# A change to a kernel

A Trainium2 kernel in Tile. Each change is traced through the code before it is run; then its result is given, and at the end why.

## The inputs

From the reference program:

~~~python
D_MODEL = 1024
BATCH = 1
SEQ = 256
DEPTH = 2
CHUNK = 64
N_META = 16
CONV_WIDTH = 31
POOL_WINDOWS = (2, 4, 8, 16)
N_POOL_GROUPS = len(POOL_WINDOWS)
POOL_GROUP = D_MODEL // N_POOL_GROUPS
D_FF = 2816
N_EXPERTS = 8
TOP_K = 2
D_FF_EXPERT = 3584
N_MIX_A = (DEPTH + 1) // 2
N_MIX_B = DEPTH // 2
N_DENSE = (DEPTH + 1) // 2
N_MOE = DEPTH // 2
RMS_EPS = 1e-6
LN_EPS = 1e-5
kernel_name = "hybrid_conv_pool_moe_encoder"
_drawn_inputs = setup_inputs
def setup_inputs(seed: int = 0) -> dict:
    key = jax.random.key(seed)
    ks = iter(jax.random.split(key, 32))
    D = D_MODEL
    def nrm(shape, fan_in):
        return jax.random.normal(next(ks), shape, jnp.float32) * (fan_in ** -0.5)
    def gain(shape):
        return 1.0 + 0.05 * jax.random.normal(next(ks), shape, jnp.float32)
    def bias(shape):
        return 0.02 * jax.random.normal(next(ks), shape, jnp.float32)
    return {
        "x": jax.random.normal(next(ks), (BATCH, SEQ, D), jnp.float32),
        "meta_tokens": jax.random.normal(next(ks), (N_META, D), jnp.float32),
        "conv_w_pw1": nrm((N_MIX_A, D, 2 * D), D),
        "conv_b_pw1": bias((N_MIX_A, 2 * D)),
        "conv_w_dw": nrm((N_MIX_A, CONV_WIDTH, D), CONV_WIDTH),
        "conv_b_dw": bias((N_MIX_A, D)),
        "conv_ln_g": gain((N_MIX_A, D)),
        "conv_ln_b": bias((N_MIX_A, D)),
        "conv_w_pw2": nrm((N_MIX_A, D, D), D),
        "conv_b_pw2": bias((N_MIX_A, D)),
        "pool_w_group": nrm((N_MIX_B, N_POOL_GROUPS, POOL_GROUP, POOL_GROUP), POOL_GROUP),
        "pool_scale": gain((N_MIX_B, D)),
        "ffn_w_gate": nrm((N_DENSE, D, D_FF), D),
        "ffn_w_up": nrm((N_DENSE, D, D_FF), D),
        "ffn_w_down": nrm((N_DENSE, D_FF, D), D_FF),
        "moe_w_router": nrm((N_MOE, D, N_EXPERTS), D),
        "moe_w_gate": nrm((N_MOE, N_EXPERTS, D, D_FF_EXPERT), D),
        "moe_w_up": nrm((N_MOE, N_EXPERTS, D, D_FF_EXPERT), D),
        "moe_w_down": nrm((N_MOE, N_EXPERTS, D_FF_EXPERT, D), D_FF_EXPERT),
        "mix_norm_g": gain((DEPTH, D)),
        "ffn_norm_g": gain((DEPTH, D)),
        "final_norm_g": gain((D,)),
    }
def setup_inputs(seed=0):
    import zlib
    import numpy as np
    out = dict(_drawn_inputs(seed))
    spreads = {}
    factors = {'conv_ln_b': 3.159}
    for name, (base, spread) in spreads.items():
        noise = np.random.default_rng([zlib.crc32(name.encode()), seed]).standard_normal(out[name].shape)
        drawn = base * np.exp(spread * noise) if base else spread * noise
        out[name] = __import__('jax').numpy.asarray(drawn.astype(out[name].dtype))
    for name, factor in factors.items():
        out[name] = (out[name] * factor).astype(out[name].dtype)
    return out
~~~

## The kernel

This version passes the check below. Parts that the changes do not touch are left out, as marked.

~~~python
import numpy as np
import concourse.bass as bass
import concourse.tile as tile
from concourse import mybir
F32 = mybir.dt.float32
F32R = mybir.dt.float32r
BF16 = mybir.dt.bfloat16
I32 = mybir.dt.int32
U32 = mybir.dt.uint32
AF = mybir.ActivationFunctionType
OP = mybir.AluOpType
PSUM = bass.MemoryType.PSUM
D = 1024
SEQ = 256
META = 16
T = SEQ + META
KC = D // 128
# ... lines 18 to 21 left out
NE = 8
# ... lines 23 to 26 left out
LN_EPS = 1e-5
RAW, RAW_BUFS, MORE_RAW = 2048, 10, (3, 2)
UNIT, W_BUFS = 1024, 4
FIRST_AHEAD, NORM_AFTER, INTERLEAVED = 3, 3, 4
WARM = [18, 18, 16, 14, 20, 48, 106]
PE_TAPS = ((4, 14), (5, TAPS), (6, TAPS), (7, TAPS))
# ... lines 33 to 39 stand in the diff
POOL_AFTER = (2, 4, 6, 7)
COLS = {}
_o = 0
for _n, _w in (("b_pw1", 16), ("w_dw", KC * TAPS), ("b_dw", KC), ("ln_g", KC), ("ln_b", KC),
               ("b_pw2", KC), ("mix_g0", KC), ("mix_g1", KC), ("ffn_g0", KC), ("ffn_g1", KC),
               ("pool_scale", KC), ("w_router", KC * NE)):
    COLS[_n] = slice(_o, _o + _w)
    _o += _w
NSMALL = _o
class Weights:
    def __init__(self, nc, raw_pool, hi_pool, lo_pool, tiles):
        self.nc, self.raw_pool, self.hi_pool, self.lo_pool = nc, raw_pool, hi_pool, lo_pool
        self.tiles, self.units = tiles, []
        for i, (_, sizes, *plain) in enumerate(tiles):
            s = 0
            for j, n in enumerate(sizes):
                self.units.append((i, s, n, j in (plain[0] if plain else ())))
# ... lines 57 to 63 stand in the diff
            self.held = pool
            return
        src, sizes, *_ = self.tiles[self.loaded]
        src = src() if callable(src) else src
        pool = pool or self.raw_pool
        t = pool.tile([128, RAW], F32, name="raw")
        s = 0
        if self.loaded == len(self.tiles) - 1:
            parts = [(n, None) for n in sizes]
        for n, behind in parts or [(sum(sizes), None)]:
            self.nc.sync.dma_start(t[:, s:s + n], src[:, s:s + n])
            if behind:
                behind()
            s += n
        self.raw[self.loaded], self.home[self.loaded] = t, pool
        self.loaded += 1
    def hi(self, upto=None):
        end = len(self.units) if upto is None else min(upto, len(self.units))
        while self.n_hi < end:
            i, s, n, plain = self.units[self.n_hi]
            if not plain and self.room >= self.ahead:
                break
            self.room += not plain
            if plain:
                self.done[self.n_hi] = (self.raw[i][:, s:s + n],)
            else:
                hi = self.hi_pool.tile([128, UNIT], F32R, name="w_hi")
                lo = self.lo_pool.tile([128, UNIT], F32R, name="w_lo")
                self.nc.scalar.copy(hi[:, :n], self.raw[i][:, s:s + n])
                self.done[self.n_hi] = (hi[:, :n], lo[:, :n])
            self.n_hi += 1
    def first(self, n_units, width):
        for j in range(n_units):
# ... lines 97 to 100 left out
            for c in range(0, n, width):
                yield self.raw[i][:, s + c:s + c + width], hi[:, c:c + width], lo[:, c:c + width]
        self.n_hi = self.n_lo = self.room = n_units
        del self.raw[0]
        self.load(self.home[0])
    def lo(self):
        while self.n_lo < self.n_hi:
            i, s, n, plain = self.units[self.n_lo]
            if not plain:
                hi, lo = self.done[self.n_lo]
                self.nc.vector.tensor_sub(lo, self.raw[i][:, s:s + n], hi.bitcast(F32))
            self.n_lo += 1
            if not plain:
                self.read(i)
    def read(self, i):
# ... lines 116 to 122 stand in the diff
            self.load(p)
    def scratch(self):
        return self.held.tile([128, RAW], F32, name="raw")
    def next(self):
        self.used += 1
        assert self.used <= self.n_lo
        return self.done.pop(self.used - 1)
    def release(self, n=1):
        for _ in range(n):
            i, *_, plain = self.units[self.freed]
            self.freed += 1
            if plain:
                self.read(i)
            else:
                self.room -= 1
        self.hi()
def body(tc, xT, w_pw1, w_pw2, w_gu, w_dn, w_pool, m_gate, m_up, m_down, small, moe_g,
# ... lines 140 to 143 left out
    PE, ACT, DVE, POOL = nc.tensor, nc.scalar, nc.vector, nc.gpsimd
    ctx = ExitStack()
    def pool(stack, name, bufs=1, **kw):
        return stack.enter_context(tc.tile_pool(name=name, bufs=bufs, reuse_waits="tile", **kw))
    ctx.enter_context(tc.manual_schedule())
    consts = pool(ctx, "consts")
    raw_pool = pool(ctx, "raw", RAW_BUFS)
    hi_pool = pool(ctx, "whi", W_BUFS)
    lo_pool = pool(ctx, "wlo", W_BUFS)
# ... lines 153 to 183 left out
    expert_at = {}
# ... lines 185 to 197 left out
    W = Weights(nc, raw_pool, hi_pool, lo_pool, tiles)
    load_x(0)
    W.load(parts=[(256, lambda k=k: load_x(k)) for k in (2, 4, 6)] +
           [(256, None), (512, None), (512, None)])
    W.load(parts=[(1024, None)] * 2)
# ... lines 203 to 205 left out
    POOL.iota(diff, pattern=[[1, SEQ]], base=0, channel_multiplier=-1,
              allow_small_or_imprecise_dtypes=True)
    diff_m = dconsts.tile([META, META], F32)
    POOL.iota(diff_m, pattern=[[1, META]], base=META, channel_multiplier=-1,
              allow_small_or_imprecise_dtypes=True)
    slots = consts.tile([128, 128], F32)
    POOL.iota(slots, pattern=[[1, 128]], base=1, channel_multiplier=0,
              allow_small_or_imprecise_dtypes=True)
# ... lines 214 to 226 left out
    ident = iw[0][:, :128]
# ... lines 228 to 233 left out
    twice = consts.tile([128, SMALL_CAP], F32)
# ... lines 235 to 237 left out
    g1 = consts.tile([128, KC], F32)
    def table(func):
        ACT.activation(spare, eps[:, 0:1], func)
    def rsqrt(dst, ms, e, scratch, n, p=128, beside=None):
        ev = RMS_EPS if e == 0 else LN_EPS
        s = scratch.tile([p, n], F32, name="rs_s", bufs=1)
        ACT.activation(s, ms, AF.Sqrt, bias=eps[:p, e:e + 1])
        if beside:
            beside()
        r0 = scratch.tile([p, n], F32, name="rs_r", bufs=1)
        DVE.reciprocal(r0, s)
        t1 = scratch.tile([p, n], F32, name="rs_t", bufs=1)
        DVE.scalar_tensor_tensor(t1, r0, -0.5, r0, op0=OP.mult, op1=OP.mult)
        DVE.scalar_tensor_tensor(t1, ms, ev, t1, op0=OP.add, op1=OP.mult)
        DVE.scalar_tensor_tensor(dst, t1, 1.5, r0, op0=OP.add, op1=OP.mult)
# ... lines 253 to 256 left out
        PE.matmul(ps, lhsT=w[0], rhs=x[0], start=first, stop=False)
        PE.matmul(ps, lhsT=w[0], rhs=x[1], start=False, stop=False)
        PE.matmul(ps, lhsT=w[1], rhs=x[0], start=False, stop=last)
# ... lines 260 to 274 left out
        ps = psum.tile([128, T], F32, name="mm")
# ... lines 276 to 283 left out
    def square(src, **kw):
        sq = tmp.tile([128, T], F32, name="sq", bufs=3)
# ... lines 286 to 293 left out
        PE.matmul(ps, lhsT=mean, rhs=x, start=(n == 0), stop=(n == KC - 1))
    with ExitStack() as cs:
# ... lines 296 to 305 left out
        for (raw, hi, lo), k in zip(W.first(2, 256), range(0, 2 * KC, 2)):
# ... lines 307 to 364 left out
        def evacuate(ps):
            waiting.append(ps)
# ... lines 367 to 387 left out
        W.ahead = FIRST_AHEAD
# ... lines 389 to 414 left out
        while diags:
# ... lines 416 to 436 left out
            if ABOUT in done and not cm:
                cm.append(pstat.tile([128, T], F32, name="cm"))
# ... lines 439 to 480 left out
        ws = [blocks(W.next(), KC) for _ in range(4)]
# ... lines 482 to 518 left out
    with ExitStack() as cs:
# ... lines 520 to 549 left out
        def pool_products(g, between=None):
            wh, wl = blocks(W.next(), 2)
            ps = [ppool.tile([128, 256], F32, name="pt") for _ in range(2)]
            ps.append(ppool.tile([META, 256], F32, name="pm", bufs=1))
# ... lines 554 to 563 left out
        for s in range(2):
# ... lines 565 to 571 left out
            for m in range(KC):
# ... lines 573 to 585 left out
                if s == 1:
                    g = col("mix_g1", m)
                    if last:
                        sq = square(h[:, m])
# ... lines 590 to 605 left out
        scratch = psum.tile([128, T], F32, name="mm")[:, :128]
# ... lines 607 to 610 left out
        yh, yl = (t.rearrange("p k t -> p (k t)")[:, :2 * D].rearrange("p (b d) -> p b d", b=2)
                  for t in (xh, xl))
        def weigh(g, src):
            d = slice(g * 256, g * 256 + 256)
            for b in range(2):
                r, hi, lo = rst[:, b:b + 1], yh[:, b, d], yl[:, b, d]
                ACT.activation(hi, src[b], AF.Copy, scale=r)
                DVE.scalar_tensor_tensor(lo, src[b], r, hi.bitcast(F32), op0=OP.mult,
                                         op1=OP.subtract)
# ... lines 620 to 629 left out
    xth = res.tile([128, 2, D], F32R, name="xth", bufs=1)
    xtl = res.tile([128, 2, D], F32R, name="xtl", bufs=1)
    rc = res.tile([128, 2, NE], F32, name="rc")
    posm = res.tile([128, 2, NE], F32, name="posm")
    posq = res.tile([128, 2, NE], F32, name="posq")
    rcq = res.tile([128, 2, NE, 3], F32, name="rcq")
    facts = res.tile([128, NE, 3], F32, name="facts")
    at = res.tile([128, NE], I32, name="at")
# ... lines 638 to 641 left out
    ids_i = res.tile([128, NE - 1], I32, name="ids_i")
    cnt_i = res.tile([128, 1], I32, name="cnt_i")
    rt = pool(ctx, "rt")
    with ExitStack() as cs:
# ... lines 646 to 689 left out
        def token_squares(i):
            src = feature_part(i)[0]
            to = src if i < 2 else feature_part(1)[0]
# ... lines 693 to 733 left out
        for t in range(2):
            ps = pp[:, t * NE:t * NE + NE]
            PE.matmul(ps, lhsT=upto, rhs=sel[:, t], start=True, stop=(t == 0))
            if t:
                PE.matmul(ps, lhsT=ones, rhs=sel[:, 0], start=False, stop=True)
        DVE.tensor_mul(posm, pp[:, :2 * NE].rearrange("p (t e) -> p t e", t=2), sel)
        token_squares(1)
        pc = tr[0][:, 0, 512 - NE:]
        for t in range(2):
            PE.matmul(pc, lhsT=ones, rhs=sel[:, t], start=(t == 0), stop=(t == 1))
# ... lines 744 to 749 left out
    def factors_of_tokens(beside):
# ... lines 751 to 753 left out
        DVE.tensor_scalar(mst, mst, 1.0 / D, None, op0=OP.mult)
        rsqrt(rst, mst, 0, rt, 2, beside=beside)
# ... lines 756 to 758 left out
        DVE.tensor_mul(dl, dl, rst)
        ACT.activation(ex, dl, AF.Exp)
    n_rest = NE - 1
    X = mybir.AxisListType.X
    def squares_of(scratch, i, n):
        t = scratch[:, 64 + 64 * i:64 + 64 * i + n * n_rest ** 2]
# ... lines 765 to 771 stand in the diff
        DVE.tensor_tensor(cmp, key[:, None, 1:].to_broadcast(shape),
                          key[:, 1:, None].to_broadcast(shape), op=OP.is_ge)
        DVE.reduce_sum(place, cmp, axis=X)
        DVE.memset(place_of[:, 0:1], 0.0)
        DVE.tensor_copy(place_of[:, 1:], place)
        DVE.tensor_tensor(hot, place[:, None, :].to_broadcast(shape),
                          slots[:, :n_rest, None].to_broadcast(shape), op=OP.is_equal)
# ... lines 779 to 784 stand in the diff
                          op0=OP.add)
        DVE.reduce_max(most, counts, axis=X)
        DVE.tensor_copy(cnt_i, most)
    def by_place(dst, src, scratch):
        shape = [128, 2, n_rest, n_rest]
        hot, t = squares_of(scratch, 0, 1), squares_of(scratch, 1, 2)
        DVE.tensor_tensor(t, src[:, :, None, 1:].to_broadcast(shape), hot.to_broadcast(shape),
                          op=OP.mult)
        DVE.reduce_sum(dst[:, :, 1:], t, axis=X)
        DVE.tensor_copy(dst[:, :, 0:1], src[:, :, 0:1])
    def of_tokens():
        for t in range(2):
            DVE.tensor_copy(rcq[:, t, :, 0], rst[:, t:t + 1].to_broadcast([128, NE]))
            DVE.tensor_copy(rcq[:, t, :, 1], token[:, t:t + 1].to_broadcast([128, NE]))
    wt = rt.tile([128, 2, 2], F32, name="wt")
    def weights_of_tokens(scratch):
        den = rt.tile([128, 2], F32, name="den")
        DVE.tensor_scalar(den, ex, 1.0, None, op0=OP.add)
        DVE.reciprocal(wt[:, :, 0], den)
        DVE.tensor_mul(wt[:, :, 1], wt[:, :, 0], ex)
        for t in range(2):
            DVE.tensor_scalar(rc[:, t], oh[:, t, 0], wt[:, t, 0:1], None, op0=OP.mult)
            DVE.scalar_tensor_tensor(rc[:, t], oh[:, t, 1], wt[:, t, 1:2], rc[:, t],
                                     op0=OP.mult, op1=OP.add)
        by_place(rcq[:, :, :, 2], rc, scratch)
    def rows_of_tokens(scratch):
        small, room = (scratch[:, i * NE:(i + 1) * NE] for i in range(2))
        has, row = (scratch[:, 32 + 16 * i:48 + 16 * i].rearrange("p (t e) -> p t e", t=2)
                    for i in range(2))
        t4, t4b = (scratch[:, 64 + 32 * i:96 + 32 * i].rearrange("p (t k e) -> p t k e", t=2, k=2)
                   for i in range(2))
        r4, m4 = (scratch[:, 128 + 4 * i:132 + 4 * i].rearrange("p (t k) -> p t k", t=2)
                  for i in range(2))
        s2, s4 = [128, 2, NE], [128, 2, 2, NE]
        DVE.tensor_scalar(small, place_of, float(BIG), None, op0=OP.is_ge)
        DVE.tensor_scalar(room, small, float(SMALL_CAP - CAP), float(CAP), op0=OP.mult, op1=OP.add)
        DVE.tensor_tensor(has, posm, room[:, None].to_broadcast(s2), op=OP.is_le)
        DVE.tensor_tensor(room, room, place_of, op=OP.mult)
        DVE.scalar_tensor_tensor(room, small, float(BIG * (CAP - SMALL_CAP) - CAP), room,
                                 op0=OP.mult, op1=OP.add)
        DVE.scalar_tensor_tensor(row, posm, -1.0, room[:, None].to_broadcast(s2),
                                 op0=OP.add, op1=OP.add)
        DVE.tensor_scalar(small, place_of, float(BIG - 1), None, op0=OP.not_equal)
        DVE.tensor_tensor(has, has, small[:, None].to_broadcast(s2), op=OP.mult)
        DVE.tensor_tensor(t4, oh, has[:, :, None].to_broadcast(s4), op=OP.mult)
        DVE.reduce_sum(m4, t4, axis=X)
        DVE.tensor_tensor(t4b, t4, row[:, :, None].to_broadcast(s4), op=OP.mult)
        DVE.reduce_sum(r4, t4b, axis=X)
        DVE.tensor_copy(rows_at, r4)
        DVE.tensor_mul(share, wt, m4)
    dense.close()
# ... lines 836 to 843 stand in the diff
            if width < 128:
                to = to.rearrange("p (a s) -> p a s", s=width)
                slot = slot[:, None].to_broadcast([128, 128 // width, width])
            if base:
                DVE.tensor_scalar(to, slot, float(base), own, op0=OP.add, op1=OP.is_equal)
            else:
                DVE.tensor_scalar(to, slot, own, None, op0=OP.is_equal)
    def gathered(ps, P, kk, width):
        for i in range(2):
            n = 0
            for x in (xth, xtl):
                for t in range(2):
                    PE.matmul(ps[:, i * width:(i + 1) * width],
# ... lines 857 to 862 stand in the diff
            PE.transpose(ps[:, i * n:(i + 1) * n], rows[:n, (kk + i) * 128:(kk + i + 1) * 128],
                         ident[:n, :n])
        src = ps[:, :2 * n].rearrange("p (i n) -> p i n", i=2)
        ACT.copy(x[:, :, :n], src)
        if not plain:
            DVE.tensor_sub(x[:, :, n:], src, x[:, :, :n].bitcast(F32))
    class Expert:
        def __init__(self, q, ws, pm):
            self.q, self.ws, self.pm, self.small = q, ws, pm, q >= BIG
            self.of, self.width = ("s", SMALL_CAP) if self.small else ("b", CAP)
            self.r, self.c = facts[:, q, 0:1], facts[:, q, 2:3]
            self.x = {}
        def tile(self, shape, dtype, name, bufs=1):
            return self.ws.tile(shape, dtype, name=name + self.of, bufs=bufs)
        def chunk(self, kk):
            n = self.width
            plain = kk == PLAIN_AT and not self.small
            self.x[kk] = self.tile(*(([128, 2, n], F32) if plain else ([128, 2, 2 * n], F32R)),
                                   "x%d" % kk)
            return self.x[kk], plain
        def assign(self, pos):
            self.P = self.ws.tile([128, 2, 128], F32R, name="P", bufs=2)
            assign(self.P, self.q, 0, self.width, pos)
        def features(self, kk, bank):
            x, plain = self.chunk(kk)
            n = self.width
            gathered(bank, self.P, kk, n)
            for i in range(2):
                g, src = g1[:, kk + i:kk + i + 1], bank[:, i * n:(i + 1) * n]
                ACT.activation(x[:, i, :n], src, AF.Copy, scale=g)
            if not plain:
                for i in range(2):
# ... lines 895 to 913 stand in the diff
        def factored_sums(self):
            self.sums = self.tile([128, SMALL_CAP], F32, "sums")
            DVE.tensor_scalar(self.sums, twice, self.r, None, op0=OP.mult)
        def back(self):
            ps = self.pm.tile([128, 512], F32, name="m")
            for t in range(2):
                PE.transpose(ps[:, t * 128:(t + 1) * 128], self.P[:, t].bitcast(F32), ident)
            last_PT.append(self.tile([128, 256], F32R, "PT"))
            ACT.copy(last_PT[0], ps[:, :256])
    last_PT, own_rows, fetched_rows = [], [], []
    dram = pool(ctx, "rows", space=bass.MemoryType.DRAM)
    x_rows = dram.tile([SEQ, D], F32, name="x_rows")
    y_rows = dram.tile([(BIG - 1) * CAP + (NE - BIG) * SMALL_CAP, D], F32, name="y_rows")
    def keep_rows(py, q, small):
        to, n = own_rows[q % 2], SMALL_CAP if small else CAP
        start = (BIG - 1) * CAP + (q - BIG) * n if small else q * n
        def keep(s):
            dst = to[:n, s * 512:(s + 1) * 512]
# ... lines 932 to 934 left out
        return [lambda: keep(0), lambda: keep(1), lambda: None,
                lambda: nc.scalar.dma_start(y_rows[start:start + n], to[:n])]
    def scatter(py, c, PT, pm, ws):
        y = {}
        def weigh(s, names=("yh", "yl")):
            yh, yl = y[s] = [ws.tile([128, 512], F32R, name=n, bufs=1) for n in names]
            ACT.activation(yh, py[s], AF.Copy, scale=c)
            DVE.scalar_tensor_tensor(yl, py[s], c, yh.bitcast(F32), op0=OP.mult,
                                     op1=OP.subtract)
        def rows(ps, s, ts=(0, 1)):
# ... lines 945 to 949 left out
    with ExitStack() as cs:
        ws = pool(cs, "mw", 2)
        pm = pool(cs, "mpm", 2, space=PSUM)
# ... lines 953 to 955 left out
        side = []
# ... lines 957 to 965 left out
        def project(ps, x, small, mid=None, behind=()):
# ... lines 967 to 999 left out
        def flip_small(gu, e):
            n = SMALL_CAP
            ps = pm.tile([128, 512], F32, name="m")
            for a, t in enumerate(gu):
                for j in range(4):
                    c = (a * 4 + j) * n
                    PE.matmul(ps[:, c:c + n], lhsT=t[:, j * 128:(j + 1) * 128], rhs=e.sums,
                              start=True, stop=True)
            v = ws.tile([128, 4 * n], F32, name="v", tag="ut", bufs=1)
            ACT.activation(v, ps[:, :4 * n], AF.Silu)
            DVE.tensor_mul(v, ps[:, 4 * n:], v)
            t = ws.tile([128, 4, 2 * n], F32R, name="hs", tag="hh", bufs=1)
            split(t[:, :, :n], t[:, :, n:], v.rearrange("p (j c) -> p j c", j=4))
            return t
        def down(py, hT, small, f, mid=None):
            for i in range(8):
                s, j = divmod(i, 4)
                if j % 2 == 0:
                    wh, wl = blocks(W.next(), 2)
                a, *b = [hT[:, j]] if small else flipped(hT, j)
                ps = py[s]
                first, last = f == 0 and j == 0, f == FT - 1 and j == 3
                PE.matmul(ps, lhsT=a, rhs=wh[:, j % 2], start=first, stop=False)
                if b:
                    PE.matmul(ps, lhsT=b[0], rhs=wh[:, j % 2], start=False, stop=False)
                PE.matmul(ps, lhsT=a, rhs=wl[:, j % 2], start=False, stop=last)
                if j % 2:
# ... lines 1027 to 1043 stand in the diff
            def products(ps, xs, src, first, last):
                t = w[:, n_w[0] % 2]
                n_w[0] += 1
                nc.sync.dma_start(t, src)
                for i, a in enumerate(xs):
                    PE.matmul(ps, lhsT=a, rhs=t, start=first and i == 0,
                              stop=last and i == len(xs) - 1)
# ... lines 1051 to 1072 stand in the diff
                        DVE.scalar_tensor_tensor(ht, pu, cr[:, 0:1], ht, op0=OP.mult, op1=OP.mult)
                        flip(ht, hT)
                        for s in range(2):
                            for j in range(4):
                                products(py[s], [t.bitcast(F32) for t in flipped(hT, j)],
                                         tile_of(m_down, q, f, s)[:, j * 512:(j + 1) * 512],
                                         f == 0 and j == 0, f == FT - 1 and j == 3)
                    ps = pm.tile([128, 512], F32, name="m")
                    for t in range(2):
                        PE.transpose(ps[:, t * 128:(t + 1) * 128], P[:, t].bitcast(F32), ident)
# ... lines 1083 to 1094 stand in the diff
        def all_features():
            token_lo(2)
            banks = [p.tile([128, 512], F32, name=n) for p, n in (
                (pm, "m"), (pm, "m"), (pg_pool, "pg"), (pu_pool, "pu"))]
            for kk, bank in zip((0, 6, 2, 4), banks):
                experts[0].features(kk, bank)
# ... lines 1101 to 1133 stand in the diff
            if last:
                W.ahead = LAST_AHEAD
# ... lines 1136 to 1150 stand in the diff
                        tile = res.tile([128, 2, D], F32, name="rows", tag=tag, bufs=1)
# ... lines 1152 to 1161 stand in the diff
                    kept[t, k] = (fetched_rows, own_rows)[k][t]
                    POOL.indirect_dma_start(
                        out=kept[t, k], out_offset=None, in_=y_rows[:, :],
                        in_offset=bass.IndirectOffsetOnAxis(ap=rows_at[:, t, k:k + 1], axis=0))
                def add_kept(t, k):
                    DVE.scalar_tensor_tensor(yacc[:, t], kept[t, k], share[:, t, k:k + 1],
                                             yacc[:, t], op0=OP.mult, op1=OP.add)
                assert not side
                for t in range(2):
                    for k in range(2):
# ... lines 1172 to 1181 stand in the diff
                new = experts[after_of[n_step]]
                behind = [lambda kk=kk, new=new: new.fetched(kk) for kk in range(0, KC, 2)]
            pg = pg_pool.tile([128, 512], F32, name="pg")
            hT = []
            def turn():
                if prev:
                    t, p = prev[0], prev[1]
                    hT.append(flip_small(t, p) if p.small else flip(t, flip_tiles()))
            project(pg, e.x, e.small, turn)
            W.release()
            if e.small:
                ht = [ws.tile([128, 512], F32, name=n, bufs=1) for n in ("ht", "ut")]
                ACT.copy(ht[0], pg)
                if f == 0:
                    e.factored_sums()
            else:
                ht = ws.tile([128, 512], F32, name="ht", bufs=1)
                ACT.activation(ht, pg, AF.Silu, scale=e.r)
            W.lo()
            pu = pu_pool.tile([128, 512], F32, name="pu")
            behind = project(pu, e.x, e.small, None, behind)
            W.release()
            if e.small:
                ACT.copy(ht[1], pu)
            else:
                DVE.scalar_tensor_tensor(ht, pu, e.r, ht, op0=OP.mult, op1=OP.mult)
            W.lo()
            for piece in behind:
                piece()
            if prev:
                _, p, pf = prev
                if pf == 0:
                    py_of[p.of] = sums(p.of)
                py = py_of[p.of]
                if last:
                    last_T = [[t[:, i] for i in range(2)] for t in [
                        ws.tile([128, 2, 256], F32R, name="last_T", tag="x%db" % k, bufs=1)
                        for k in (0, 2)]]
                down(py, hT[0], p.small, pf, (lambda: flip(ht, last_T)) if last else None)
                if pf == FT - 1:
                    side[:0] = keep_rows(py, p.q, p.small)
            prev = ht, e, f
        assert not side
        weigh, rows = scatter(py, experts[BIG - 1].c, last_PT[0], pm, ws)
        sq = ws.tile([128, 2, 2], F32, name="sq", bufs=1)
        r = ws.tile([128, 2], F32, name="r", bufs=1)
        junk = ws.tile([128, 512], F32, name="junk", tag="ht", bufs=1)
        cols = [slice(s * 512, s * 512 + 512) for s in range(2)]
        sums_of = {}
        def put(s):
            sums_of[s] = [p.tile([128, 512], F32, name=n)
                          for p, n in (((pg_pool, "pg"), (pu_pool, "pu")),
                                       ((py_pool, "pys0"), (py_pool, "pys1")))[s]]
            rows(sums_of[s], s)
        def add(s, t):
            y = yacc[:, t, cols[s]]
            DVE.tensor_add(y, sums_of[s][t], y)
# ... lines 1239 to 1247 stand in the diff
                    table(AF.Sqrt)
                wh, wl = blocks(W.next(), 2)
                x = [flipped(last_T, j + i) for i in range(2)]
                for i in range(2):
                    for p in range(2):
                        PE.matmul(py[s], lhsT=x[i][p], rhs=wh[:, i], start=False, stop=False)
                if s and j:
                    put(0)
                for i in range(2):
                    PE.matmul(py[s], lhsT=x[i][0], rhs=wl[:, i], start=False,
                              stop=j == 2 and i == 1)
                beside()
            if s:
                add(0, 0)
                add(0, 1)
# ... lines 1263 to 1285 stand in the diff
    chunks = lambda a: c(a.reshape(-1, 128).T)
    x = np.concatenate([i["meta_tokens"], i["x"][0]], axis=0)
    a = {}
    a["xT"] = c(x.reshape(T, KC, 128).transpose(2, 1, 0))
    w = i["conv_w_pw1"][0].reshape(KC, 128, 2, KC, 128)
# ... lines 1291 to 1293 left out
    w = np.stack([i["ffn_w_gate"][0], i["ffn_w_up"][0]], axis=1).reshape(KC, 128, 2, FC, 128)
# ... lines 1295 to 1312 left out
    a["small"] = c(np.concatenate([parts[n] for n in COLS], axis=1))
    a["moe_g"] = c(i["ffn_norm_g"][1])
# ... lines 1315 to 1328 left out
~~~

## The check

Each version is built for the chip and then run in the instruction-level simulator with its race detector on. The run must end, and the outputs must be finite and agree with the reference within bounds. A version can fail by a data race, a semaphore race, a deadlock, NaN or inf, wrong values, a read of memory that it has not written, or a refusal by the build. The simulator fills memory that was never written with NaN and refuses most reads of bytes that still belong to an earlier tile. Tile gives a tile its slot at its first write; tiles of one tag take their slots in the order in which the code first writes them, while other ready work may be reordered; a deadlock over slots is found when the kernel is built.

## Change 1, to the kernel above

~~~diff
--- before.py
+++ after.py
@@ -33,7 +33,7 @@
 DG, SOONER, SUMS_LAG = 8, 12, 2
 ABOUT = 5
 LINE = 16
-ALONE, SUMS_FROM, QUIET = 6, 3, 3
+ALONE, IDS_AT, COUNT_AT, SUMS_FROM, QUIET = 6, 1, 2, 4, 3
 PLAIN_AT = 6
 BIG, CAP, SMALL_CAP = 5, 128, 64
 LAST_AHEAD, LAST_FLIP, LAST_TABLE = 3, 3, (0, 2)
@@ -57,7 +57,7 @@
                 s += n
         self.left = [len(sizes) for _, sizes, *_ in tiles]
         self.raw, self.home, self.done, self.ahead = {}, {}, {}, W_BUFS
-        self.held, self.room = None, 0
+        self.held, self.once, self.room = None, None, 0
         self.loaded = self.n_hi = self.n_lo = self.used = self.freed = 0
     def load(self, pool=None, parts=None):
         if self.loaded == len(self.tiles):
@@ -116,7 +116,8 @@
         self.left[i] -= 1
         if not self.left[i]:
             del self.raw[i]
-            self.load(self.home[i])
+            if self.home[i] is not self.once:
+                self.load(self.home[i])
     def more(self, pool, stack, i):
         p = pool(stack, "more_raw%d" % i, MORE_RAW[i])
         for _ in range(MORE_RAW[i]):
@@ -765,7 +766,7 @@
         return t.rearrange("p (t q e) -> p t q e", t=n, q=n_rest)
     def places(scratch):
         hot, cmp = (squares_of(scratch, i, 1)[:, 0] for i in range(2))
-        key, place, most = scratch[:, :NE], scratch[:, NE:NE + n_rest], scratch[:, 2 * NE:2 * NE + 1]
+        key, place = scratch[:, :NE], scratch[:, NE:NE + n_rest]
         shape = [128, n_rest, n_rest]
         DVE.scalar_tensor_tensor(key, counts, float(NE), slots[:, :NE], op0=OP.mult,
                                  op1=OP.subtract)
@@ -779,6 +780,10 @@
         DVE.tensor_tensor(cmp, hot, slots[:, None, :n_rest].to_broadcast(shape), op=OP.mult)
         DVE.reduce_sum(place, cmp, axis=X)
         DVE.tensor_copy(ids_i, place)
+    def count_most(scratch):
+        hot, cmp = (squares_of(scratch, i, 1)[:, 0] for i in range(2))
+        most = scratch[:, 0:1]
+        shape = [128, n_rest, n_rest]
         DVE.tensor_tensor(cmp, hot, counts[:, None, 1:].to_broadcast(shape), op=OP.mult)
         DVE.reduce_sum(counts[:, 1:], cmp, axis=X)
         DVE.tensor_scalar(counts[:, BIG:], counts[:, BIG:], float(CAP - SMALL_CAP), None,
@@ -836,8 +841,8 @@
     hs.close()
     cds.close()
     W.more(pool, ctx, 1)
-    yacc = pool(ctx, "yacc").tile([128, 2, D], F32, name="yacc")
-    POOL.memset(yacc, 0.0)
+    W.once = pool(ctx, "once")
+    W.load(W.once)
     def assign(P, q, base, width, pos):
         for t in range(2):
             to, slot, own = P[:, t], slots[:, :width], pos[:, t, q:q + 1]
@@ -857,6 +862,10 @@
                               lhsT=x[:, t, (kk + i) * 128:(kk + i + 1) * 128],
                               rhs=P[:, t, :width], start=(n == 0), stop=(n == 3))
                     n += 1
+    def fetch_rows(rows, q, n):
+        POOL.indirect_dma_start(
+            out=rows[:n], out_offset=None, in_=x_rows[:, :],
+            in_offset=bass.IndirectOffsetOnAxis(ap=at[:n, q:q + 1], axis=0))
     def gathered_rows(x, rows, kk, n, pm, plain):
         ps = pm.tile([128, 512], F32, name="m")
         for i in range(2):
@@ -895,19 +904,17 @@
                     g, src = g1[:, kk + i:kk + i + 1], bank[:, i * n:(i + 1) * n]
                     DVE.scalar_tensor_tensor(x[:, i, n:], src, g, x[:, i, :n].bitcast(F32),
                                              op0=OP.mult, op1=OP.subtract)
-        def factors(self):
-            ps = self.pm.tile([128, 512], F32, name="m")
+        def factors(self, n=3):
+            self.f = self.pm.tile([128, 512], F32, name="m")
             for t in range(2):
-                PE.matmul(ps[:, :3], lhsT=self.P[:, t].bitcast(F32), rhs=rcq[:, t, self.q],
-                          start=(t == 0), stop=(t == 1))
-            DVE.tensor_copy(facts[:, self.q], ps[:, :3])
-            DVE.tensor_copy(at[:, self.q:self.q + 1], ps[:, 1:2])
+                PE.matmul(self.f[:, :n], lhsT=self.P[:, t].bitcast(F32),
+                          rhs=rcq[:, t, self.q, :n], start=(t == 0), stop=(t == 1))
+        def known(self, n=3):
+            DVE.tensor_copy(facts[:, self.q, :n], self.f[:, :n])
+            DVE.tensor_copy(at[:, self.q:self.q + 1], self.f[:, 1:2])
         def fetch(self, rows):
-            n = self.width
             self.rows = rows
-            POOL.indirect_dma_start(
-                out=rows[:n], out_offset=None, in_=x_rows[:, :],
-                in_offset=bass.IndirectOffsetOnAxis(ap=at[:n, self.q:self.q + 1], axis=0))
+            fetch_rows(rows, self.q, self.width)
         def fetched(self, kk):
             x, plain = self.chunk(kk)
             gathered_rows(x, self.rows, kk, self.width, self.pm, plain)
@@ -1027,17 +1034,15 @@
                     if i == LAST_FLIP and mid:
                         mid()
                     beside()
-        def second_groups():
-            count = nc.values_load(cnt_i[0:1, 0:1], min_val=0, max_val=SEQ + CAP - SMALL_CAP,
-                                   skip_runtime_bounds_check_because="a count of the SEQ tokens")
+        def second_groups(count):
             hT = flip_tiles()
-            x = {kk: ws.tile([128, 2, 128], F32, name="x", tag="x%ds" % kk, bufs=1)
-                 for kk in range(0, KC, 2)}
-            w = ws.tile([128, 2, 512], F32, name="w", tag="yh", bufs=1)
-            ht = ws.tile([128, 512], F32, name="ut", bufs=1)
+            tile = raw_pool.tile([128, RAW], F32, name="raw")
+            x = tile[:, :1024].rearrange("p (k s) -> p k s", k=KC)
+            w = tile[:, 1024:].rearrange("p (n c) -> p n c", n=2)
+            ht = ws.tile([128, 512], F32, name="ht", bufs=1)
             cr = ws.tile([128, LINE], F32, name="cr2", bufs=1)[:, :3]
-            PT = hT[0][0][:, :256]
-            P = ws.tile([128, 2, 128], F32R, name="P", bufs=2)
+            P = ws.tile([128, 2, 128], F32R, name="P", bufs=1)
+            PT = ws.tile([128, 256], F32R, name="PT", tag="PTb", bufs=1)
             pg, pu = [p.tile([128, 512], F32, name=n) for p, n in ((pg_pool, "pg"), (pu_pool, "pu"))]
             py = sums("s")
             n_w = [0]
@@ -1051,22 +1056,20 @@
             with tc.If(count > CAP, preferred_fallthrough_block=False):
                 for q in range(NE):
                     assign(P, q, CAP if q < BIG else SMALL_CAP, 128, posq)
-                    for kk in range(0, KC, 2):
-                        ps = pm.tile([128, 512], F32, name="m")
-                        gathered(ps, P, kk, 128)
-                        for i in range(2):
-                            ACT.activation(x[kk][:, i], ps[:, i * 128:(i + 1) * 128], AF.Copy,
-                                           scale=g1[:, kk + i:kk + i + 1])
                     ps = pm.tile([128, 512], F32, name="m")
                     for t in range(2):
                         PE.matmul(ps[:, :3], lhsT=P[:, t].bitcast(F32), rhs=rcq[:, t, q],
                                   start=(t == 0), stop=(t == 1))
                     DVE.tensor_copy(cr, ps[:, :3])
+                    DVE.tensor_copy(at[:, q:q + 1], ps[:, 1:2])
+                    fetch_rows(fetched_rows[0], q, 128)
+                    for kk in range(0, KC, 2):
+                        gathered_rows(x[:, kk:kk + 2], fetched_rows[0], kk, 128, pm, True)
                     for f in range(FT):
                         for src, ps in ((m_gate, pg), (m_up, pu)):
                             for k in range(KC):
                                 p, i = divmod(k, KC // 2)
-                                products(ps, [x[k - k % 2][:, k % 2]],
+                                products(ps, [x[:, k]],
                                          tile_of(src, q, f, p)[:, i * 512:(i + 1) * 512],
                                          k == 0, k == KC - 1)
                         ACT.activation(ht, pg, AF.Silu, scale=cr[:, 0:1])
@@ -1083,12 +1086,13 @@
                     ACT.copy(PT, ps[:, :256])
                     weigh, rows = scatter(py, cr[:, 2:3], PT, pm, ws)
                     for s in range(2):
-                        weigh(s, ("ht", "yl"))
+                        weigh(s)
                         for t in range(2):
                             ps = pm.tile([128, 512], F32, name="m")
                             rows([ps], s, [t])
                             y = yacc[:, t, s * 512:(s + 1) * 512]
                             DVE.tensor_add(y, ps, y)
+                norm_and_store()
         experts = {0: Expert(0, ws, pm)}
         experts[0].assign(posm)
         after_assign()
@@ -1101,33 +1105,33 @@
         factors_of_tokens(all_features)
         exponentials()
         scratch = ws.tile([128, 256], F32, name="scratch", tag="PTb", bufs=1)
-        places(scratch)
-        by_place(posq, posm, scratch)
-        for q in range(1, NE):
-            expert_at[q] = nc.values_load(
-                ids_i[0:1, q - 1:q], engines=(mybir.EngineType.SP,), min_val=1, max_val=NE - 1,
-                skip_runtime_bounds_check_because="each is one of experts 1 to 7")
         of_tokens()
-        weights_of_tokens(scratch)
-        second_groups()
         gain1 = [ws.tile([128, 256], F32, name="gain1", tag="x%ds" % kk, bufs=1)
                  for kk in range(0, KC, 2)]
         for i, t in enumerate(gain1):
-            nc.scalar.dma_start(t, bass.AP(tensor=moe_g.tensor, offset=moe_g.offset + i * 256,
+            nc.gpsimd.dma_start(t, bass.AP(tensor=moe_g.tensor, offset=moe_g.offset + i * 256,
                                            ap=[[0, 128], [1, 256]]))
         table(AF.Silu)
-        side += [experts[0].factors, lambda: rows_of_tokens(scratch),
-                 lambda: DVE.tensor_add(twice, ident[:, :64], ident[:, 64:128])]
+        side += [lambda: experts[0].factors(2),
+                 lambda: (experts[0].known(2), places(scratch)),
+                 lambda: (count_most(scratch), by_place(posq, posm, scratch)),
+                 lambda: (weights_of_tokens(scratch),
+                          DVE.tensor_add(twice, ident[:, :64], ident[:, 64:128]))]
+        before = lambda: None
         for q in range(1, NE):
             e = experts[q] = Expert(q, ws, pm)
-            side += [lambda e=e: e.assign(posq), e.factors]
+            side += [lambda e=e, before=before: (before(), e.assign(posq)), e.factors]
+            before = e.known
             if q == BIG - 1:
                 side.append(e.back)
+        side.append(before)
         after_of = {ALONE - 1: BIG}
         for n_step, (q, f) in enumerate(steps):
             if f == FT - 1 and q + 1 not in (BIG, NE):
                 after_of[n_step] = q + 1
         prev, py_of, n_fetched = None, {}, 0
+        def fetch(q):
+            experts[q].fetch(fetched_rows[n_fetched % 2])
         for n_step, (q, f) in enumerate(steps):
             e = experts[q]
             last = n_step == len(steps) - 1
@@ -1136,15 +1140,24 @@
                 gain = W.scratch()
                 nc.scalar.dma_start(gain[:, :D], bass.AP(
                     tensor=final_g.tensor, offset=final_g.offset, ap=[[0, 128], [1, D]]))
+            if n_step == IDS_AT:
+                for i in range(1, NE):
+                    expert_at[i] = nc.values_load(
+                        ids_i[0:1, i - 1:i], engines=(mybir.EngineType.SP,), min_val=1,
+                        max_val=NE - 1,
+                        skip_runtime_bounds_check_because="each is one of experts 1 to 7")
+            if n_step == COUNT_AT:
+                count = nc.values_load(cnt_i[0:1, 0:1], min_val=0,
+                                       max_val=SEQ + CAP - SMALL_CAP,
+                                       skip_runtime_bounds_check_because="a count of SEQ tokens")
             if n_step == SUMS_FROM:
+                yacc = W.once.tile([128, 2, D], F32, name="raw")
                 x_of = {}
-                def sums_begin(t):
+                def gains(t):
                     x_of[t] = ws.tile([128, D], F32, name="x_of", tag="yh", bufs=1)
-                    DVE.tensor_add(x_of[t], xth[:, t].bitcast(F32), xtl[:, t].bitcast(F32))
-                def gains(t):
                     for i, g in enumerate(gain1):
-                        x = x_of[t][:, i * 256:(i + 1) * 256]
-                        DVE.tensor_mul(x, x, g)
+                        c = slice(i * 256, (i + 1) * 256)
+                        DVE.tensor_mul(x_of[t][:, c], yacc[:, t, c], g)
                     nc.gpsimd.dma_start(x_rows[t * 128:(t + 1) * 128], x_of[t])
                 def freed():
                     for rows, tag in ((own_rows, "xth"), (fetched_rows, "xtl")):
@@ -1152,10 +1165,11 @@
                         rows += [tile[:, i] for i in range(2)]
                 pieces = []
                 for t in range(2):
-                    pieces += [lambda t=t: sums_begin(t),
-                               lambda t=t: DVE.tensor_add(yacc[:, t], x_of[t], yacc[:, t]),
+                    pieces += [lambda t=t: DVE.tensor_add(yacc[:, t], xth[:, t].bitcast(F32),
+                                                          xtl[:, t].bitcast(F32)),
                                lambda t=t: gains(t)]
-                side[:0] = pieces + [freed]
+                temp = ws.tile([128, 256], F32, name="scratch", tag="ut", bufs=1)
+                side[:0] = pieces + [freed, lambda: rows_of_tokens(temp)]
             if n_step == len(steps) - 1:
                 kept = {}
                 def bring(t, k):
@@ -1172,10 +1186,11 @@
                         bring(t, k)
                 side += [lambda: None] * 5
                 side += [lambda t=t, k=k: add_kept(t, k) for t in range(2) for k in range(2)]
-            if n_step + 1 in after_of:
-                new = after_of[n_step + 1]
-                assert n_step > SUMS_FROM
-                experts[new].fetch(fetched_rows[n_fetched % 2])
+            if n_step + 1 in after_of and n_step > SUMS_FROM:
+                fetch(after_of[n_step + 1])
+                n_fetched += 1
+            if n_step in after_of and n_step - 1 <= SUMS_FROM:
+                fetch(after_of[n_step])
                 n_fetched += 1
             behind = []
             if n_step in after_of:
@@ -1239,9 +1254,10 @@
         def squares(s, t):
             ACT.activation(junk, yacc[:, t, cols[s]], AF.Square, scale=D ** -0.5,
                            accum_out=sq[:, s, t:t + 1])
-        o = [ws.tile([128, 512], F32, name="o", tag=k, bufs=1) for k in ("x4b", "ut")]
+        o = [[ws.tile([128, 512], F32, name="o", tag=k, bufs=1), own_rows[t][:, :512]]
+             for t, k in enumerate(("x4b", "ut"))]
         def gained(t):
-            POOL.tensor_mul(o[t], yacc[:, t, cols[0]], gain[:, :512])
+            POOL.tensor_mul(o[t][0], yacc[:, t, cols[0]], gain[:, :512])
         for s in range(2):
             for j in range(0, 4, 2):
                 if (s, j) == LAST_TABLE:
@@ -1263,23 +1279,26 @@
             weigh(s, (("yh", "yl"), ("hh", "hl"))[s])
         warm(pm.tile([128, 512], F32, name="m")[:, :128], WARM[4])
         put(1)
-        for t in range(2):
-            gained(t)
-            squares(0, t)
-        for t in range(2):
-            add(1, t)
-            squares(1, t)
-        DVE.tensor_add(sq[:, 0], sq[:, 0], sq[:, 1])
-        rsqrt(r, sq[:, 0], 0, ws, 2)
-        for t in range(2):
-            for s in range(2):
-                y, f = yacc[:, t, cols[s]], r[:, t:t + 1]
-                if s == 0:
-                    y = o[t]
-                    ACT.activation(y, y, AF.Copy, scale=f)
-                else:
-                    DVE.scalar_tensor_tensor(y, y, f, gain[:, 512:D], op0=OP.mult, op1=OP.mult)
-                (nc.scalar, nc.sync)[s].dma_start(out[t * 128:(t + 1) * 128, cols[s]], y)
+        def norm_and_store(add=lambda s, t: None):
+            for t in range(2):
+                gained(t)
+                squares(0, t)
+            for t in range(2):
+                add(1, t)
+                squares(1, t)
+            DVE.tensor_add(sq[:, 0], sq[:, 0], sq[:, 1])
+            rsqrt(r, sq[:, 0], 0, ws, 2)
+            for t in range(2):
+                for s in range(2):
+                    y, f = o[t][s], r[:, t:t + 1]
+                    if s == 0:
+                        ACT.activation(y, y, AF.Copy, scale=f)
+                    else:
+                        DVE.scalar_tensor_tensor(y, yacc[:, t, cols[1]], f, gain[:, 512:D],
+                                                 op0=OP.mult, op1=OP.mult)
+                    (nc.scalar, nc.sync)[s].dma_start(out[t * 128:(t + 1) * 128, cols[s]], y)
+        norm_and_store(add)
+        second_groups(count)
     ctx.close()
 def layout(i):
     c = np.ascontiguousarray
~~~

### Trace

1. Hunks in order.
- Constants: `IDS_AT` 1 and `COUNT_AT` 2 are new, and `SUMS_FROM` moves from 3 to 4.
- `Weights`: `once` is added, and `read` skips the reload for a tile whose home is `once`.
- `places` is split, and the tail becomes `count_most(scratch)`.
- The `yacc` pool and its memset go. Pool `once` (tag `raw`, one slot, 8 KiB) takes a weight tile, later `yacc`.
- `fetch_rows` is factored out. `factors`/`known` are split, with `self.f` (pm tag `m`) living between them.
- `second_groups(count)` changes its tiles: one `raw` tile for `x` and `w`, `ht` (tag `ht`), `P` (bufs=1), `PT` (tag `PTb`). It fetches rows from `x_rows` and ends with `norm_and_store()`.
- Setup: the side list is rebuilt and `gain1` DMAs move to gpsimd.
- Main loop: register loads move to steps 1 and 2, `yacc` is built from xth+xtl, `rows_of_tokens` uses `temp` (tag `ut`), and the fetch conditions change.
- Tail: `o` holds two pieces per token half, `norm_and_store` becomes a function, and `second_groups(count)` runs last.

2. `once`. Is its weight tile read before `yacc` is written at step 4? Slots are 10+3+2+1 = 16 tiles. A gate or up matrix is 8×512 = 4096 columns, two tiles; a down slice is also two. Before step 4 the consumption is 4 steps × 4 plus 3 downs × 2 = 22 tiles. The `once` tile is within 16 of the boundary, so its `tensor_sub(lo, self.raw[i]...)` is emitted first. `if self.home[i] is not self.once` keeps later weights out. `held` therefore never becomes `once`, and `gain` cannot take `yacc`'s slot. Size: 2×1024×4 = 8192 bytes, equal to RAW×4.

3. `yacc` without the memset. `DVE.tensor_add(yacc[:, t], xth..., xtl...)` writes all 1024 columns for t=0 and t=1 before `gains(t)` and before `add_kept`. Every element read has been written.

4. The split of `places`. `count_most` needs `hot` at columns 64 to 112, which `places` wrote in the same scratch; its `cmp` starts at 128, and `most` overwrites column 0, the dead `key`. `by_place` then reads `hot` and writes from 128. `weights_of_tokens` again needs only `hot`. All come before `e.back`, which takes tag `PTb` for q=4. Order in `side` closes this.

5. `factors(2)` for expert 0 leaves `facts[:, 0, 2]` unwritten. Who reads it? The only printed consumer of `.c` is `experts[BIG - 1].c`, q=4, which uses three columns. For q=1, `rcq[..., 2]` was written by `weights_of_tokens`, piece 4, before its factors.

6. Step timing. `ids_i` is written by piece 2, `cnt_i` by piece 3, and the loads stand at steps 1 and 2. The number of `beside()` calls in `project` is in left-out lines. Expert 0 has 7 × 6 = 42 tiles, while about 20 are loaded by step 1, so `expert_at` is set before a dynamic load needs it.

7. Fetch conditions. `after_of` has 5 (ALONE−1) → expert 5. At step 4, `n_step > SUMS_FROM` is false. At step 5, `n_step - 1 <= SUMS_FROM` is 4 <= 4, so it fetches there, once, after step 4's `freed`. The next key is 6, taken one step ahead by the first condition.

8. `self.f` across pieces holds one of two `m` slots; another product between the pieces has the second slot, which each use frees. `known` stands at the head of the next side piece. No printed line requests two other live `m` tiles in that gap.

9. `gain1` on gpsimd: no cast, a repeated source, an SBUF destination; legal. Its tags `x%ds` are read at step 4 and taken by the small expert in step 5. `temp` with tag `ut` is used whole inside one piece before the small experts' `ut`.

10. `second_groups` data. `x[:, kk:kk + 2]` is [128, 2, 128] fp32, and `gathered_rows` with plain=True writes all of it. `x_rows` already holds the gain, so dropping the `g1` scale is consistent. Empty slots give id 0 with r and c zero, contributing zero. `fetched_rows[0]` is free, since `add_kept` has been emitted.

11. Does the first `norm_and_store(add)` spoil `yacc` for the second? Column half 1 now goes to `own_rows[t][:, :512]` instead of in place, and half 0 goes to `o[t][0]`. `yacc` stays the raw sum. The second call recomputes `sq`, `r` and the output.

12. Tile lifetimes in the tail. The tiles now live through the If are those that the second `norm_and_store()` uses: `sq`, `r`, `junk`, `o`, `gain`, `yacc`. Which tags do they hold? `o` holds `x4b` and `ut`; `gain` holds a `raw` slot of a held pool; and `junk = ws.tile([128, 512], F32, name="junk", tag="ht", bufs=1)` holds `ht`.

13. Against that stand the new requests in `second_groups`, among them `raw` in `raw_pool`, `cr2`, `P`, `PTb`, `yh`, `yl`, and `ht = ws.tile([128, 512], F32, name="ht", bufs=1)`. The last has default tag `ht` in the same `ws`, with one slot.

14. Run in order. First call: `squares(0, 0)` does `ACT.activation(junk, ...)`, giving `junk` the single `ht` slot. Then in the If, q=0, f=0: `ACT.activation(ht, pg, AF.Silu, ...)` is the first write of `ht` and must wait for `junk` to be released. A release follows all accessors of a tile. After the q loop, `norm_and_store()` calls `squares`, which writes the same `junk` object again. That write comes after `ht` in the code, on the same ACT stream and inside the same If. So `ht` waits for `junk`, whose last access lies behind `ht`.

15. Could a second slot rescue it? Both calls pass `bufs=1`, as do the loop's `ht` tiles, so the pool's default 2 does not apply. Could `junk` be a new tile per call? It is created once, outside `norm_and_store`. In the earlier version the one use of `junk` came last and `second_groups` ran before it, so no such overlap existed. The If's count being small at run time does not help, because slots are assigned while building.

16. `P` at bufs=1 beside `bufs=2` in `Expert.assign` is a mismatch whose handling no printed line settles; it carries no weight here. `PTb`, `yh`, `hh` and the PSUM tags are all past their last use when requested.

17. Weighing: data flow, values and earlier slots close, apart from the unseen `beside()` counts. The `junk`/`ht` cycle on one slot is certain on every schedule and is met at build. The forecast is a slot deadlock found by the build.

Verdict before the run: it deadlocks (chance of passing: 10 in 100).

### Result

The version was refused by the build.

~~~text
AssertionError: In a pool, same tags must have the same bufs, align_bytes and offset, but bufs 1 != 2 or align_bytes 32 != 32 or offset None != None for P
  line 1345, in kernel: body(tc, out=out, **aps)
  line 1301, in body: second_groups(count)
  line 1044, in second_groups: P = ws.tile([128, 2, 128], F32R, name="P", bufs=1)
~~~

## Trying a fix

Step 16 saw this mismatch and gave it no weight: line 1044 requests `P` with 1 buffer, while `Expert.assign` gave that `ws` tag 2. The repair restores 2. Step 14's separate cycle, reached next, needs `junk` released between the two norm calls, hence a tile per `squares` call.

~~~diff
--- before.py
+++ after.py
@@ -1042,5 +1042,5 @@
             ht = ws.tile([128, 512], F32, name="ht", bufs=1)
             cr = ws.tile([128, LINE], F32, name="cr2", bufs=1)[:, :3]
-            P = ws.tile([128, 2, 128], F32R, name="P", bufs=1)
+            P = ws.tile([128, 2, 128], F32R, name="P", bufs=2)
             PT = ws.tile([128, 256], F32R, name="PT", tag="PTb", bufs=1)
             pg, pu = [p.tile([128, 512], F32, name=n) for p, n in ((pg_pool, "pg"), (pu_pool, "pu"))]
@@ -1241,5 +1241,4 @@
         sq = ws.tile([128, 2, 2], F32, name="sq", bufs=1)
         r = ws.tile([128, 2], F32, name="r", bufs=1)
-        junk = ws.tile([128, 512], F32, name="junk", tag="ht", bufs=1)
         cols = [slice(s * 512, s * 512 + 512) for s in range(2)]
         sums_of = {}
@@ -1253,4 +1252,5 @@
             DVE.tensor_add(y, sums_of[s][t], y)
         def squares(s, t):
+            junk = ws.tile([128, 512], F32, name="junk", tag="ht", bufs=1)
             ACT.activation(junk, yacc[:, t, cols[s]], AF.Square, scale=D ** -0.5,
                            accum_out=sq[:, s, t:t + 1])
~~~

Both `P` requests now name 2 buffers, which the tag already had, so no space is added. Each `junk` ends with its own activation, so `ht` can take the slot inside the If and later give it back to the second call's `junk`. The other tags printed with equal counts agree. What remains open is the number of `beside()` calls before `known`, the register loads and `freed`, and slot hand-overs inside the If through left-out lines. Chance of passing: 66 in 100.

The patched version passed the check.

The run confirms the build and check, on the simulator and not on a chip. The patch cures the fault: `P` asks for the 2 buffers its tag has, giving up only the line's `bufs=1`. The first try's "reached next" is unproven: the `junk` hunk was not tested alone.

## Why change 1 failed

Tiles of one tag in one pool share one set of slots, so each request must name the same count. The wrapper `tile` of `Expert` adds `self.of` to names, but `assign` calls `self.ws.tile` directly, so its tag stays plain `P` in the `ws` that `second_groups` uses. Before the change both requests gave `bufs=2`, and that agreement protected the line.

On a chip. The build refuses this version, so no program exists and nothing reaches a chip.

The trace in hindsight. Step 16 went wrong. It dismissed the mismatch as something "no printed line settles". The removed line `P = ws.tile([128, 2, 128], F32R, name="P", bufs=2)` showed the value being made to disagree with `Expert.assign`, and a tag that shares `bufs` slots has no meaning with two counts. Step 15 used the agreement of `bufs=1` on `ht` as evidence, yet did not apply that test to `P`.

Steps 12 to 15 argue a second fault, `junk` against `ht`. No run tested it alone; the patched version does not have it, as `junk` is now made inside `squares`. Step 17 ranked it first although the `tile()` call raises earlier.

Step 8 is false for one case where it puts `known` at the head of the next side piece: for q=4, `e.back` is a piece of its own between `e.factors` and the piece with `known`, and it requests an `m` tile itself. That is the second live one, which fits the two slots of `pm`; the patched version keeps this order and passed.

To carry over. When a change adds a tile request or alters its `bufs`, alignment, offset or tag, compare it with every other request of that tag in the same pool, including those inside helper classes; the build refuses unequal values at the call, before slots are assigned.
